# A change to a kernel

A Trainium2 kernel in raw Bass. Each change is traced through the code before it is run; then its result is given, and at the end why.

## The inputs

From the reference program:

~~~python
D_MODEL = 1024
BATCH = 1
SEQ = 512
DEPTH = 2
EPS = 1e-6
MLSTM_HEADS = 4
MLSTM_HEAD_DIM = 128
MLSTM_WIDTH = MLSTM_HEADS * MLSTM_HEAD_DIM
MLSTM_CHUNK = 128
CONV_GROUPS = 4
CONV_CH = D_MODEL // 2
CONV_K = 3
IN0_WIDTH = 4 * MLSTM_WIDTH + 2 * MLSTM_HEADS + 3 * CONV_CH
MIX0_WIDTH = MLSTM_WIDTH + CONV_CH
SB_HEADS = 16
SB_HEAD_DIM = D_MODEL // SB_HEADS
SB_BLOCK = 128
PEER_HEADS = 8
PEER_NKEYS = 128
PEER_EXPERTS = PEER_NKEYS * PEER_NKEYS
PEER_QDIM = 256
PEER_HALF = PEER_QDIM // 2
PEER_TOPK = 16
PEER_TOKEN_BLOCK = 128
kernel_name = "hybrid_mlstm_conv_stickbreak_peer"
_drawn_inputs = setup_inputs
def setup_inputs(seed: int = 0) -> dict:
    key = jax.random.key(seed)
    ks = iter(jax.random.split(key, 40))
    nrm = lambda shape, s: jax.random.normal(next(ks), shape, jnp.float32) * s
    gain = lambda n: 1.0 + 0.02 * jax.random.normal(next(ks), (n,), jnp.float32)
    D = D_MODEL
    inp = {}
    inp["x"] = nrm((BATCH, SEQ, D), 1.0)
    inp["c"] = nrm((BATCH, D), 1.0)
    inp["l0_ada_w"] = nrm((D, 6 * D), 0.2 * D ** -0.5)
    inp["l0_ada_b"] = nrm((6 * D,), 0.01)
    inp["l0_norm_mix"] = gain(D)
    inp["l0_w_in"] = nrm((D, IN0_WIDTH), D ** -0.5)
    inp["l0_b_igate"] = nrm((MLSTM_HEADS,), 0.5)
    inp["l0_b_fgate"] = jnp.linspace(3.0, 6.0, MLSTM_HEADS, dtype=jnp.float32) + nrm((MLSTM_HEADS,), 0.1)
    inp["l0_conv_w"] = nrm((CONV_K, CONV_CH), CONV_K ** -0.5)
    inp["l0_mlstm_norm"] = gain(MLSTM_WIDTH)
    inp["l0_w_out"] = nrm((MIX0_WIDTH, D), MIX0_WIDTH ** -0.5)
    inp["l0_norm_ffn"] = gain(D)
    inp["l0_peer_wq"] = nrm((D, PEER_HEADS * PEER_QDIM), D ** -0.5)
    inp["l0_peer_k1"] = nrm((PEER_NKEYS, PEER_HALF), PEER_HALF ** -0.5)
    inp["l0_peer_k2"] = nrm((PEER_NKEYS, PEER_HALF), PEER_HALF ** -0.5)
    inp["l0_peer_u"] = nrm((PEER_EXPERTS, D), D ** -0.5)
    inp["l0_peer_v"] = nrm((PEER_EXPERTS, D), PEER_HEADS ** -0.5)
    inp["l1_ada_w"] = nrm((D, 6 * D), 0.2 * D ** -0.5)
    inp["l1_ada_b"] = nrm((6 * D,), 0.01)
    inp["l1_norm_mix"] = gain(D)
    inp["l1_w_qkv"] = nrm((D, 3 * D), D ** -0.5)
    inp["l1_q_norm"] = gain(SB_HEAD_DIM)
    inp["l1_k_norm"] = gain(SB_HEAD_DIM)
    inp["l1_w_out"] = nrm((D, D), D ** -0.5)
    inp["l1_norm_ffn"] = gain(D)
    inp["l1_peer_wq"] = nrm((D, PEER_HEADS * PEER_QDIM), D ** -0.5)
    inp["l1_peer_k1"] = nrm((PEER_NKEYS, PEER_HALF), PEER_HALF ** -0.5)
    inp["l1_peer_k2"] = nrm((PEER_NKEYS, PEER_HALF), PEER_HALF ** -0.5)
    inp["l1_peer_u"] = nrm((PEER_EXPERTS, D), D ** -0.5)
    inp["l1_peer_v"] = nrm((PEER_EXPERTS, D), PEER_HEADS ** -0.5)
    return inp
def setup_inputs(seed=0):
    import zlib
    import numpy as np
    out = dict(_drawn_inputs(seed))
    spreads = {}
    factors = {'l0_b_igate': 43.312,
     'l0_mlstm_norm': 2.868,
     'l1_ada_b': 2.75,
     'l1_norm_mix': 3.281,
     'l1_q_norm': 6.577,
     'l1_k_norm': 6.454,
     'l1_norm_ffn': 10.156}
    for name, (base, spread) in spreads.items():
        noise = np.random.default_rng([zlib.crc32(name.encode()), seed]).standard_normal(out[name].shape)
        drawn = base * np.exp(spread * noise) if base else spread * noise
        out[name] = __import__('jax').numpy.asarray(drawn.astype(out[name].dtype))
    for name, factor in factors.items():
        out[name] = (out[name] * factor).astype(out[name].dtype)
    return out
~~~

## The kernel

This version passes the check below. Parts that the changes do not touch are left out, as marked.

~~~python
from contextlib import ExitStack
import concourse.bass as bass
from concourse import mybir
F32 = mybir.dt.float32
F32R = mybir.dt.float32r
BF16 = mybir.dt.bfloat16
U32 = mybir.dt.uint32
ALU = mybir.AluOpType
ACT = mybir.ActivationFunctionType
AX_X = mybir.AxisListType.X
ds = bass.ds
P = 128
SEQ = 512
D = 1024
DC = D // P
EPS = 1e-6
CH = SEQ // P
HEADS = 4
SB_HEADS = 16
HD = D // SB_HEADS
# ... lines 21 to 24 left out
KEPT = 4
A_RING = 4
UNIT = 4
# ... lines 28 to 32 left out
PICKS = PH * TOPK
# ... lines 34 to 38 left out
PIECES = 4
# ... lines 40 to 49 left out
Z_HALF = 96
# ... lines 51 to 60 left out
assert Z_AT < Z_HALF
LOWEST = -3.0e38
PAIRS = ((0, 1, 16), (1, 3, 8), (3, 7, 4), (7, 15, 2), (15, 16, 1))
N_PAIRS = sum((end - first) * w for first, end, w in PAIRS)
PAIR_FROM = [sum((min(a, end) - min(a, first)) * w for first, end, w in PAIRS) for a in range(TOPK)]
# ... lines 66 to 68 left out
NO_SIGN = 0x7FFFFFFF
# ... lines 70 to 85 left out
OUTP = (OUT0, OUT1)
RING = 4
# ... lines 88 to 101 left out
HALF = SEQ // 2
HALF_CH = CH // 2
NORM_COUNTS = {"sq": DC, "acc": DC, "var": 1, "std": 1, "root": 1, "rstd": 1, "y": DC, "hi": DC, "lo": DC}
# ... lines 105 to 107 left out
    return {name: n * layer for name, n in COUNTS.items()}
def normed(tag, name):
    def count(t):
        if t in HALVED:
            return DC + 2 if name in ("sq", "acc") else 2 * NORM_COUNTS[name]
# ... lines 113 to 124 stand in the diff
OUT1_COL = QKV_COL + QKV_DOTS
N_ADA = 10 * DC
ADA_SPARE = 4
OUT_FIRST = 3
DOTS_AHEAD = 3
LATE_ROWS = 4
EVAC = evacuators()
assert len(EVAC) == N_TILES
def emptied(kind, t):
    return EVAC[:t + 1].count(kind)
def build(nc, stream, x_t, c, ada, ada_b, gains, gate_b, conv_w, mnorm, keys, qk_norm, u0, v0, u1, v1, out_t):
# ... lines 136 to 138 left out
    place = [base]
    def sb(name, shape, dt=F32):
        size = mybir.dt.size(dt)
        for n in shape[1:]:
            size *= n
        t = nc.alloc_sbuf_tensor_at(name, shape, dt, offset=place[0])
        place[0] += -(-size // 64) * 64
        assert place[0] <= limit, (name, place[0], limit)
        return t
    ident = sb("ident", [P, P])
    identb = sb("identb", [P, P], BF16)
    ones = sb("ones", [P, P])
    mean = sb("mean", [P, 1])
    root_mean = sb("root_mean", [P, CH])
    halfones = sb("halfones", [P, P])
# ... lines 154 to 159 stand in the diff
    adab = sb("adab", [P, 2, ADA])
    gain = sb("gain", [P, 4, DC])
    scol = sb("scol", [P, 4, DC])
    g1p = sb("g1p", [P, 4, DC])
    gateb = sb("gateb", [HEADS, 2])
# ... lines 165 to 182 left out
    arena = place[0]
    place[0] = h_lo_at
    rowsel_f = sb("rowsel_f", [LOW_ROW + HEADS, HEADS, P])
    place[0] = arena
    KB = 1024
    ada_first = sb("ada_first", [P, DC, 2, D])
    place[0] = arena + 64 * KB
# ... lines 190 to 192 left out
    assert place[0] <= limit
    place[0] = arena
# ... lines 195 to 216 left out
    assert place[0] <= arena + 82 * KB
    place[0] = arena + 82 * KB
    ada_more = sb("ada_more", [P, 2, D])
    qw, den_w = kT, vT
    place[0] = rrow_at
    num_sq = sb("num_sq", [P, 2, SEQ], F32R)
    ones_r = sb("ones_r", [P, P], F32R)
    place[0] = temp_at
# ... lines 225 to 229 left out
    assert place[0] <= temp_at + 3 * HEADS * SEQ * 4
    place[0] = arena
    aq = sb("aq", [P, DC, SEQ])
    ak = sb("ak", [P, DC, SEQ])
    av = sb("av", [P, CH, D])
    work_at = place[0]
    qf = sb("qf", [P, 2, SEQ])
    qsq = sb("qsq", [P, 2, SEQ])
    qrs = sb("qrs", [P, SEQ])
    qsq_hi = sb("qsq_hi", [P, 2, SEQ], F32R)
    qsq_lo = sb("qsq_lo", [P, SEQ], F32R)
# ... lines 241 to 259 stand in the diff
    place[0] = arena
    ada_out = sb("ada_out", [P, ADA_SPARE, D])
    place[0] = arena + 64 * KB
    ada_mid = sb("ada_mid", [P, ADA_SPARE, D])
    place[0] = arena
    sc = sb("sc", [P, N_WQ, CH, NKEYS])
    place[0] = arena
    pick = sb("pick", [P, TOPK, CH * PH, TOPK])
    place[0] = arena + N_WQ * SEQ * 4
# ... lines 269 to 271 left out
    i16 = sb("i16", [P, CH, PH, 2, TOPK], U32)
# ... lines 273 to 276 left out
    topi = sb("topi", [P, CH, PH, TOPK], U32)
# ... lines 278 to 280 left out
    place[0] = arena + N_WQ * SEQ * 4
    pos = sb("pos", [P, 2, CH * PH * TOPK], U32)
    fifteen = sb("fifteen", [P, CH * PH * TOPK], U32)
    i16d = sb("i16d", [P, CH * PH, 2, TOPK])
    place[0] = ranked_end
    assert place[0] <= limit - 4 * SEQ * 4
    place[0] = arena
# ... lines 288 to 293 left out
    place[0] = max(place[0], ranked_end)
    h_rows = sb("h_rows", [P, D])
    row_of = sb("row_of", [P, PICKS], U32)
# ... lines 297 to 299 left out
    assert place[0] <= limit - 4 * DENSE_T * 4 - (limit % 64)
    place[0] = arena
    y_rows = sb("y_rows", [P, DENSE_C, D])
    place[0] = hot_at
    plane = sb("plane", [P, 2, QUAD, 2, NKEYS], F32R)
    gel_at = limit - 4 * DENSE_T * 4 - (limit % 64)
    place[0] = gel_at
    gel = sb("gel", [P, 4, DENSE_T])
    place[0] = arena
    gates = sb("gates", [P, 2, STORED, UNIT, BATCH])
    gin = sb("gin", [P, 2, UNIT, DENSE_T])
    place[0] = arena + 2 * NKEYS * BATCH * 4
    a_hi = sb("a_hi", [P, A_RING, DENSE_T], F32R)
    a_lo = sb("a_lo", [P, A_RING, DENSE_T], F32R)
    assert place[0] <= ranked_end
    place[0] = h_lo_at
    v_rows = sb("v_rows", [P, V_ROWS, D])
    place[0] = h_hi_at
# ... lines 318 to 321 left out
    banks = ctx.enter_context(nc.psum_tensor("banks", [P, RING, SEQ], F32))
    bank = [banks[:, i, :] for i in range(RING)]
    gbank = [ctx.enter_context(nc.psum_tensor(f"gbank{i}", [P, QUAD, 2, NKEYS], F32)) for i in range(2)]
    misc = [gbank[i // 2][:, 2 * (i % 2):2 * (i % 2) + 2].rearrange("p t n e -> p (t n e)") for i in range(4)]
    keys_at = bank[2][:, 0:NKEYS]
    high_part = bank[2][:, NKEYS:]
    posf = gbank[1][:].rearrange("p (n t) m e -> p n (t m e)", n=2)
    sums = [[misc[2], misc[3]], [bank[2], bank[3]], [bank[0], bank[1]]]
    def square_sums_of(tag):
        return bank[3] if tag == "n1" else misc[0]
    sems = {}
    def S(name):
        if name not in sems:
            sems[name] = ctx.enter_context(nc.semaphore(name))
        return sems[name]
    landed = [S(f"landed{i}") for i in range(RING)]
    split_hi, split_lo, tile_done = S("split_hi"), S("split_lo"), S("tile_done")
    emptied_sem = {"a": S("emptied_a"), "d": S("emptied_d")}
    def wait(eng, sem, value):
        if isinstance(value, int) and value <= 0:
            return
# ... lines 343 to 352 stand in the diff
        def load(i, s):
            sp_.dma_start(raw[:, s, :], stream[ds(i * RING + s, 1), :, :].rearrange("a p n -> p (a n)")
                          ).then_inc(landed[s], 16)
        def load_x(q):
            rows = slice(2 * q, 2 * q + 2)
            sp_.dma_start(xT[:, rows, :], x_t[:, rows, :]).then_inc(S(f"x_landed{q}"), 16)
        def load_first_ada(k):
            sp_.dma_start(ada_first[:, k, :, :], ada[0:2 * DC].rearrange("(s k) p n -> k p s n", s=2)[k]
                          ).then_inc(S(f"ada_part{k}"), 16)
        sp_.dma_start(cvec[:], c.partition_broadcast(P)).then_inc(S("c_landed"), 16)
# ... lines 363 to 375 left out
        def load_after(t, off=0):
            sp_.wait_ge(split_lo, t - RING + 1 + off)
            sp_.dma_start(raw[:, t % RING, :], stream[ds(t + off, 1), :, :].rearrange("a p n -> p (a n)")
                          ).then_inc(landed[t % RING], 16)
        def loads(first, end):
            rounds = (end - first) // RING
            with sp_.Fori(0, rounds) as i:
# ... lines 383 to 386 left out
        def load_unit(layer, u):
            past = counted(layer)
            if u >= 2:
                sp_.wait_ge(S("acted"), past["acted"] + UNIT * (u - 1))
            own = ds((u * UNIT - KEPT) % NKEYS, UNIT)
            sp_.dma_start(gates[:, u % 2, :, :, :], g_dram[layer].rearrange("b p e t -> p b e t")[
                :, :, own, :]).then_inc(S(f"unit{u % 2}"), 16)
            if u * UNIT >= KEPT:
                if u == 2:
                    for s in range(4):
                        sp_.wait_ge(S(f"gel_stored{s}"), past["gel_stored"] + 16 * (NKEYS // 4 - 1))
                sp_.dma_start(gin[:, u % 2, :, :], gel_dram[layer].rearrange("e p t -> p e t")[
                    :, own, :]).then_inc(S(f"unit{u % 2}"), 16)
# ... lines 400 to 406 stand in the diff
                     (k_lo[:, m, :], k_lo[:, m, :]))
            for n, pair in enumerate(sides):
                for half, x in enumerate(pair):
                    rows = slice(HD * half, HD * half + HD)
                    sp_.dma_start(stacks[h % 2][rows, n, :].bitcast(F32), x[own, :].bitcast(F32)
                                  ).then_inc(S(f"stacked{h % 2}"), 16)
        done = RING
        for layer in range(2):
            past, v0_ = counted(layer), DENSE[layer] + NKEYS
            if layer:
# ... lines 417 to 419 left out
                for h in range(1, SB_HEADS):
# ... lines 421 to 423 left out
            for s in range(2):
                sp_.wait_ge(S(f"stored{s}"), past[f"stored{s}"] + 16 * PIECES * ((STORED + 1 - s) // 2))
            for s in range(4):
                sp_.wait_ge(S(f"gel_stored{s}"), past["gel_stored"] + 16 * (2 * UNIT // 4))
# ... lines 428 to 435 left out
        sp_.wait_ge(S("out_stored"), 16 * DC)
    @block.gpsimd
    def _(pool):
# ... lines 439 to 446 left out
        for t, v in ((ident, 0.0), (identb, 0.0), (ones, 1.0), (halfones, 1.0), (negtri, -1.0),
                     (masked, MASKED), (causal, 1.0)):
# ... lines 449 to 451 left out
        for t in (ident, identb):
# ... lines 453 to 458 left out
        for t in (negtri, masked):
# ... lines 460 to 469 left out
        def low(t, off=0):
            s = t % RING
            pool.wait_ge(split_hi, t + 1 + off)
            pool.tensor_tensor(w_lo[:, s, :], raw[:, s, :], w_hi[:, s, :].bitcast(F32),
                               ALU.subtract).then_inc(split_lo, 1)
        def lows(first, end):
            wait(pool, split_lo, first)
# ... lines 477 to 482 left out
        def u_fetch(layer, j):
            past = counted(layer)
            wait(pool, S("dotted"), past["dotted"] + j - U_ROWS + 1)
# ... lines 486 to 488 left out
        def v_fetch(layer, j):
            past = counted(layer)
            wait(pool, S("added"), past["added"] + j - V_ROWS + 1)
# ... lines 492 to 494 left out
        def peer(layer):
# ... lines 496 to 507 left out
            for j in range(PICKS):
                v_fetch(layer, j)
                dotted = dot_beside(j - V_ROWS)
                if dotted is not None and dotted + U_ROWS - 1 < PICKS:
# ... lines 512 to 541 stand in the diff
    def _(act):
        def high(t, off=0):
            if t >= N_TILES:
                return
            s = t % RING
            act.wait_ge(landed[s], 16 * (t // RING + 1) + off * (16 // RING))
            wait(act, tile_done, t - RING + 1 + off)
# ... lines 549 to 553 left out
        def square(tag, k, x_ready):
            act.wait_ge(*x_ready)
            wait(act, S("norm_acc"), normed(tag, "acc") + k - 1)
            act.activation(sq[:, k % 2, :], xT[:, k, :], ACT.Square).then_inc(S("norm_sq"), 1)
        def ada_load(n):
            b = n % 4
            wait(act, S("ada_used"), n - 3)
# ... lines 561 to 592 left out
        def row_log():
            act.wait_ge(S("row_abs"), 1)
            act.preload_act_table_set("natural_log_exp_and_others")
            link(act.activation(t1[:], t1[:], ACT.Exp, scale=-1.0))
            act.activation(t1[:], t1[:], ACT.Ln, bias=1.0).then_inc(S("row_ln"), 1)
        def row_exps():
            act.wait_ge(S("row_m"), 1)
            for k in range(CH):
                mp = small[:, 0, k:k + 1]
                act.activation(iwrow[:, k, :], mrow[:, k, :], ACT.Exp, scale=-1.0, bias=mp)
                act.activation(rows[0:HEADS, 1, k, :], mrow[:, k, :], ACT.Exp, scale=-1.0, bias=mp)
                act.activation(small[:, 3, k:k + 1], small[:, 1, k:k + 1], ACT.Exp, scale=-1.0, bias=mp)
            act.activation(rows[0:HEADS, 0], mrow[:], ACT.Copy)
            act.activation(rows[0:HEADS, 2], emrow[:], ACT.Exp, scale=-1.0)
            act.activation(emrow[:], emrow[:], ACT.Exp, scale=-1.0).then_inc(S("row_exp"), 1)
            act.wait_ge(S("r_tp"), 1)
            for k in range(CH):
                last = act.activation(wrow[:, k, :], rrow[:, k, :], ACT.Exp, bias=small[:, 2, k:k + 1])
            last.then_inc(S("row_w"), 1)
        def head_work(h, step, beside=None):
            if step == 0:
# ... lines 614 to 617 left out
                act.activation(pt[:], pt[:], ACT.Exp, scale=-1.0).then_inc(S("d_exp"), 1)
            elif step == 2:
# ... lines 620 to 625 left out
                if beside is not None:
                    high(beside)
            elif step == 3:
# ... lines 629 to 633 left out
        for m in range(N_IN):
# ... lines 635 to 640 left out
            b = bank[t % RING]
# ... lines 642 to 647 left out
            elif which == 0:
                act.activation(qT[:, k, :], b[:], ACT.Copy, scale=float(P) ** -0.5).then_inc(e, 1)
            elif which == 6:
# ... lines 651 to 655 left out
            if m == 2:
                act.activation(rows[:].rearrange("p r c t -> p (r c) t"), ones[0:LOW_ROW + HEADS].unsqueeze(1).to_broadcast(
# ... lines 658 to 664 left out
            if m == ADA_FROM - 1:
                act.wait_ge(S("norm_lo"), normed("n0", "lo") + DC)
# ... lines 667 to 671 left out
        def mixed(h):
            act.wait_ge(S("mix"), h + 1)
            act.activation(h_hi[:, h, :], qT[:, h, :], ACT.Copy).then_inc(S("mix_hi"), 1)
# ... lines 675 to 681 left out
        def half_square(layer, m, half):
            own, tag = slice(half * HALF, half * HALF + HALF), f"f{layer}"
# ... lines 684 to 688 left out
            act.activation(sq[:, m % 2, own], xT[:, m, own], ACT.Square).then_inc(S("norm_sq"), 1)
        def half_root(layer, half):
            own, tag = slice(half * HALF_CH, half * HALF_CH + HALF_CH), f"f{layer}"
            act.wait_ge(S("norm_var"), normed(tag, "var") + half + 1)
            act.activation(root_mean[:, own], root_mean[:, own], ACT.Sqrt).then_inc(S("norm_std"), 1)
        def half_highs(layer, half):
            own, tag = slice(half * HALF, half * HALF + HALF), f"f{layer}"
# ... lines 696 to 722 left out
        def peer(layer):
# ... lines 724 to 731 left out
            for m in range(N_WQ):
# ... lines 733 to 735 left out
                wait(act, S("scores"), past["scores"] + m - 1)
# ... lines 737 to 743 left out
            def u_tile(n, off=0, quads=()):
# ... lines 745 to 749 left out
                wait(act, stored[s], past["gel_stored"] + 16 * (n // 4) + off * 4)
                act.activation(gel[:, s, :], bank[t % 2][:, 0:DENSE_T], ACT.Gelu).then_inc(emptied_sem["a"], 1)
# ... lines 752 to 771 left out
            act.activation(ex[:, 2, :, :], ex[:, 2, :, :], ACT.Exp).then_inc(S("gate_exp"), 1)
# ... lines 773 to 796 left out
            def store_piece(b, i):
                own = slice(i * NKEYS // PIECES, (i + 1) * NKEYS // PIECES)
                act.wait_ge(S("g_out"), past["g_out"] + BATCH_QUADS * (b + 1))
                act.dma_start(g_dram[layer][b][:, own].rearrange("p e t -> p (e t)"),
                              stage[:, b % 2, own, :].rearrange("p e t -> p (e t)")).then_inc(S(f"stored{b % 2}"), 16)
# ... lines 802 to 818 left out
            def gelu_rows(n):
                own = slice(n * Z_HALF, Z_HALF if n == 0 else PICKS)
                act.wait_ge(S("dotted"), past["dotted"] + own.stop)
                act.activation(z[:, own], z[:, own], ACT.Gelu).then_inc(S("z_gel"), 1)
# ... lines 823 to 847 left out
        act.activation(negtri_r[:], negtri[:], ACT.Copy)
# ... lines 849 to 853 left out
        def v_out(k):
            act.wait_ge(S("av_tp"), k + 1)
            act.activation(av[:, :, k * P:(k + 1) * P], misc[k % 2][:].rearrange("p (c n) -> p c n", c=CH),
                           ACT.Copy).then_inc(S("av_out"), 1)
        for m in range(N_QKV):
# ... lines 859 to 861 left out
            if m < 2 * DC:
                wait(act, S("qk_done"), m - 1)
                act.activation(qsq[:, m % 2, :], bank[t % RING][:], ACT.Square)
                act.activation(qsq_hi[:, m % 2, :], bank[t % RING][:], ACT.Square)
                act.activation(qf[:, m % 2, :], bank[t % RING][:], ACT.Copy
                               ).then_inc(emptied_sem["a"], 1)
            else:
                if m < 2 * DC + 2:
                    act.wait_ge(S("qk_done"), m - 1)
                wait(act, S("av_tp"), m - 2 * DC - 1)
                act.activation(qf[:, m % 2, :], bank[t % RING][:], ACT.Copy
# ... lines 873 to 878 left out
                spare_load(ada_mid, QKV_COL, OUT_DOTS, m - 2 * DC + ADA_SPARE)
            elif 2 * DC + 2 <= m < 2 * DC + 6:
                for i in range(2):
                    spare_load(ada_mid, QKV_COL, OUT_DOTS, ADA_SPARE + 2 * (m - 2 * DC - 2) + i)
# ... lines 883 to 911 stand in the diff
        for m in range(DC):
            act.wait_ge(emptied_sem["d"], emptied("d", N_TILES - 1) - DC + m + 1)
            act.dma_start(out_t[:, m, :], xT[:, m, :]).then_inc(S("out_stored"), 16)
    @block.tensor
    def _(pe):
        def tile(t, hi, lo, off=0, ready=None, width=SEQ, more=None):
            b = bank[t % RING]
# ... lines 919 to 922 left out
            for k in range(DC):
# ... lines 924 to 929 left out
                pe.matmul(out, wh, lo(k), start=False, stop=False)
# ... lines 931 to 936 left out
        def u_tile(t, off=0, ready=None):
            pe.wait_ge(split_lo, t + 1 + off)
            pe.wait_ge(emptied_sem["a"], emptied("a", t - 2) + off)
            out = bank[t % 2][:, 0:DENSE_T]
# ... lines 941 to 949 left out
        def v_tile(layer, v):
# ... lines 951 to 957 left out
            hi, lo = w_hi[:, t % RING, :], w_lo[:, t % RING, :]
            for c in range(DENSE_C):
                own = slice(c * P, (c + 1) * P)
                ah, al = a_hi[:, v % A_RING, own], a_lo[:, v % A_RING, own]
                for a, w in ((ah, hi), (al, hi), (ah, lo)):
                    for half in range(2):
                        mm = pe.matmul(sums[c][half][:], a, w[:, half * SEQ:(half + 1) * SEQ],
                                       start=(v == 0 and a is ah and w is hi), stop=(v == NKEYS - 1 and w is lo))
# ... lines 966 to 968 left out
        def turn_sums(layer):
# ... lines 970 to 972 left out
            for k in range(DC):
                if k >= 4:
                    pe.wait_ge(emptied_sem["d"], emptied("d", DENSE[layer] + 2 * NKEYS - DC + k - 4))
                own = slice(k * P, (k + 1) * P)
                for c in range(CH):
                    rows = y_rows[:, c, own] if c < DENSE_C else fetched[:, own]
                    last = pe.transpose(misc[k % 4][:, c * P:(c + 1) * P], rows, ident[:])
                last.then_inc(S("turned"), 1)
        def norm(tag):
            first, out = BY_VECTOR[tag], square_sums_of(tag)
            if first:
                pe.wait_ge(S("norm_acc"), normed(tag, "acc") + first)
                for c in range(CH):
                    pe.matmul(out[:, c:c + 1], acc[:, c * P:(c + 1) * P], mean[:], start=(c == 0), stop=False,
                              skip_group_check=True)
            for k in range(first, DC):
                pe.wait_ge(S("norm_sq"), normed(tag, "sq") + k + 1)
                for c in range(CH):
                    last = pe.matmul(out[:, c:c + 1], sq[:, k % 2, c * P:(c + 1) * P], mean[:],
                                     start=(k == 0 and c == 0), stop=(k == DC - 1), skip_group_check=True)
# ... lines 993 to 996 left out
            for c in range(CH):
                last = pe.matmul(misc[1][:, c * P:(c + 1) * P], root_mean[:, c:c + 1].to_broadcast([P, P]), ident[:],
# ... lines 999 to 1004 left out
        def highs(t, k, first):
            w = slice(k * P, (k + 1) * P)
            pe.matmul(bank[t % RING][:], w_hi[:, t % RING, w], h_hi[:, k, :], start=first, stop=False)
            pe.matmul(bank[t % RING][:], w_lo[:, t % RING, w], h_hi[:, k, :], start=False, stop=False)
        def lows(t, k, last):
            mm = pe.matmul(bank[t % RING][:], w_hi[:, t % RING, k * P:(k + 1) * P], h_lo[:, k, :], start=False,
# ... lines 1011 to 1013 left out
        def ends_and_first(layer):
            tag, ends, t0 = f"f{layer}", OUTP[layer] + N_OUT - 2, WQ[layer]
            def own(half):
                return slice(half * HALF, half * HALF + HALF)
            def product(t, k, w, h, half, start=False, stop=False):
                b = misc[2 + t - ends] if half and t < t0 else bank[t % RING]
                return pe.matmul(b[:, own(half)], w[:, t % RING, k * P:(k + 1) * P], h[:, k, own(half)],
# ... lines 1021 to 1027 left out
            def sums_of(half):
                out, chunks = misc[0], range(half * HALF_CH, half * HALF_CH + HALF_CH)
                pe.wait_ge(S("norm_acc"), normed(tag, "acc") + DC - 1 + 2 * half)
                for c in chunks:
                    pe.matmul(out[:, c:c + 1], acc[:, c * P:(c + 1) * P], mean[:], start=(c == 0), stop=False,
                              skip_group_check=True)
                pe.wait_ge(S("norm_sq"), normed(tag, "sq") + DC + 2 * half)
                for c in chunks:
                    last = pe.matmul(out[:, c:c + 1], sq[:, 1, c * P:(c + 1) * P], mean[:], start=False, stop=True,
                                     skip_group_check=True)
# ... lines 1038 to 1050 left out
            def first_lows(half):
                for t in (t0, t0 + 1):
                    for k in range(DC):
                        if t == t0:
                            pe.wait_ge(S("norm_lo"), normed(tag, "lo") + half * DC + k + 1)
# ... lines 1056 to 1074 left out
        def first_tiles(tag, t0):
# ... lines 1076 to 1081 left out
            for t in (t0, t0 + 1):
                for k in range(DC):
                    if t == t0:
                        pe.wait_ge(S("norm_lo"), normed(tag, "lo") + k + 1)
# ... lines 1086 to 1106 left out
        def head_work(h, step):
            if step == 0:
                wait(pe, S("hm_var"), h)
                wait(pe, S("hm"), h)
# ... lines 1111 to 1151 left out
        def in_tiles():
            late = IN0 + RING - 1
            for k in range(DC):
# ... lines 1155 to 1160 left out
                pe.wait_ge(S("norm_lo"), normed("n0", "lo") + k + 1)
# ... lines 1162 to 1201 left out
        def mixed_low(k):
            if k < HEADS:
                pe.wait_ge(S("mix_lo"), k + 1)
            else:
                pe.wait_ge(S("conv_lo"), k - HEADS + 1)
        def out_tiles():
            for k in [*range(HEADS, DC), *range(HEADS)]:
# ... lines 1209 to 1213 left out
                mixed_low(k)
# ... lines 1215 to 1219 left out
        def peer(layer):
            past = counted(layer)
            def scores(m):
                pe.wait_ge(emptied_sem["a"], emptied("a", WQ[layer] + m))
                wait(pe, S("sc"), past["sc"] + m - 1)
# ... lines 1225 to 1228 left out
            for m in range(N_WQ):
                if m == 0:
                    ends_and_first(layer)
                elif m >= 2:
# ... lines 1233 to 1237 left out
            def turn_h():
                for k in range(DC):
                    out = gbank[1][:].rearrange("p t n e -> p (t n) e")[:, k, :]
                    for n, h in enumerate((h_hi, h_lo)):
# ... lines 1242 to 1280 left out
        def square_sums(m):
            pe.wait_ge(S("half_r"), 1)
            pe.wait_ge(S("qsq_lo"), m + 1)
            wait(pe, S("qk_var"), m - 1)
# ... lines 1285 to 1287 left out
        def turn_v(k):
            pe.wait_ge(emptied_sem["a"], emptied("a", QKV1 + 2 * DC + k))
            wait(pe, S("av_out"), k - 1)
# ... lines 1291 to 1294 left out
        for m in range(N_QKV):
            if m == 0:
                first_tiles("n1", QKV1)
            elif m >= 2:
# ... lines 1299 to 1302 left out
                turn_v(m - 2 * DC - 1)
        turn_v(DC - 1)
        pe.wait_ge(S("neg"), 1)
        pe.wait_ge(S("qk_done"), 2 * DC)
        pe.wait_ge(S("av_out"), DC)
# ... lines 1308 to 1352 stand in the diff
            h_tile(OUT1 + m)
        peer(1)
    @block.vector
    def _(dve):
        links = [0]
# ... lines 1358 to 1383 left out
        def first_lows(t):
            dve.wait_ge(split_hi, t + 1)
            dve.tensor_tensor(w_lo[:, t, :], raw[:, t, :], w_hi[:, t, :].bitcast(F32), ALU.subtract
# ... lines 1387 to 1397 left out
        def norm(tag, n):
# ... lines 1399 to 1402 left out
            for k in range(DC):
                dve.wait_ge(S("norm_y"), normed(tag, "y") + k + 1)
                dve.wait_ge(S("norm_hi"), normed(tag, "hi") + k + 1)
                dve.scalar_tensor_tensor(out=h_lo[:, k, :], in0=hw[:, k, :], scalar=mod[:, l, part + k:part + k + 1],
                                         in1=h_hi[:, k, :].bitcast(F32), op0=ALU.add, op1=ALU.subtract
                                         ).then_inc(S("norm_lo"), 1)
        def x_update(t, m, n, off=0, width=SEQ):
# ... lines 1410 to 1413 left out
            dve.scalar_tensor_tensor(out=x, in0=bank[t % RING][:, 0:width], scalar=g1p[:, n, m:m + 1],
# ... lines 1415 to 1440 left out
        def first_low(k):
            dve.wait_ge(S("norm_hi"), normed("n0", "hi") + k + 1)
            dve.scalar_tensor_tensor(out=h_lo[:, k, :], in0=hw[:, k, :], scalar=mod[:, 0, k:k + 1],
                                     in1=h_hi[:, k, :].bitcast(F32), op0=ALU.add, op1=ALU.subtract
# ... lines 1445 to 1457 left out
        dve.tensor_scalar(t1[:].bitcast(U32), lf[:].bitcast(U32), NO_SIGN, None, ALU.bitwise_and
# ... lines 1459 to 1465 left out
        link(dve.scalar_tensor_tensor(out=scanb[:, 0, :, H:], in0=lf[:], scalar=0.0, in1=t1[:],
                                      op0=ALU.min, op1=ALU.subtract))
# ... lines 1468 to 1510 left out
        def head_work(h, step):
# ... lines 1512 to 1540 left out
            elif step == 2:
# ... lines 1542 to 1546 left out
                dve.tensor_tensor(num_sq[:, 1, :], w1, num_sq[:, 0, :].bitcast(F32), ALU.subtract).then_inc(S("hm_low"), 1)
            else:
# ... lines 1549 to 1552 left out
                if h == HEADS - 1:
                    for k in range(HEADS):
                        dve.wait_ge(S("conv_hi"), k + 1)
                        dve.tensor_tensor(h_lo[:, HEADS + k, :], chT[:, k, :], h_hi[:, HEADS + k, :].bitcast(F32),
                                          ALU.subtract).then_inc(S("conv_lo"), 1)
# ... lines 1558 to 1600 left out
        def half_update(layer, m, half):
            own, t = slice(half * HALF, half * HALF + HALF), OUTP[layer] + m
# ... lines 1603 to 1612 left out
        def half_add(layer, half):
            own = slice(half * HALF, half * HALF + HALF)
# ... lines 1615 to 1617 left out
            dve.tensor_tensor(acc[:, own], acc[:, own], sq[:, 0, own], ALU.add).then_inc(S("norm_acc"), 1)
        def half_mean(layer, half):
            own = slice(half * HALF_CH, half * HALF_CH + HALF_CH)
            dve.wait_ge(S("norm_acc"), normed(f"f{layer}", "acc") + DC + 2 * half)
            dve.tensor_scalar(root_mean[:, own], misc[0][:, own], EPS, None, ALU.add).then_inc(S("norm_var"), 1)
        def half_root(layer, half):
            own = slice(half * HALF_CH, half * HALF_CH + HALF_CH)
            dve.wait_ge(S("norm_std"), normed(f"f{layer}", "std") + half + 1)
            dve.reciprocal(root_mean[:, own], root_mean[:, own]).then_inc(S("norm_root"), 1)
        def half_scaled(layer, half):
            own, tag = slice(half * HALF, half * HALF + HALF), f"f{layer}"
            dve.wait_ge(S("norm_rstd"), normed(tag, "rstd") + half + 1)
            for k in range(DC):
                dve.scalar_tensor_tensor(out=hw[:, k, own], in0=xT[:, k, own], scalar=scol[:, 2 * layer + 1, k:k + 1],
                                         in1=misc[1][:, own], op0=ALU.mult, op1=ALU.mult).then_inc(S("norm_y"), 1)
        def half_low(layer, half, k):
            own, tag = slice(half * HALF, half * HALF + HALF), f"f{layer}"
# ... lines 1635 to 1664 left out
        def peer(layer):
# ... lines 1666 to 1714 left out
            dve.tensor_tensor(ex[:, 2, :, :, :], topv[:], topv[:, :, :, 0:1].to_broadcast([P, CH, PH, TOPK]),
                              ALU.subtract).then_inc(S("gate_arg"), 1)
# ... lines 1717 to 1755 left out
            def low(t, off=0):
                s = t % RING
                dve.wait_ge(split_hi, t + 1 + off)
                dve.tensor_tensor(w_lo[:, s, :], raw[:, s, :], w_hi[:, s, :].bitcast(F32),
                                  ALU.subtract).then_inc(split_lo, 1)
            def one_hots(q):
# ... lines 1762 to 1770 left out
                dve.tensor_tensor(plane[:, q % 2, :, 0, :], hot[:, q % 2, 1].bitcast(F32),
                                  high_part[:, tok].unsqueeze(2).to_broadcast(wide), ALU.mult
# ... lines 1773 to 1786 left out
            def add_row(j):
                if j in (0, Z_HALF):
                    own = slice(j, PICKS if j else Z_HALF)
                    dve.wait_ge(S("z_gel"), past["z_gel"] + (2 if j else 1))
                    link(dve.tensor_tensor(share[:, own], share[:, own], z[:, own], ALU.mult))
# ... lines 1792 to 1814 left out
            def a_low(n, off=0):
                hi, lo = a_hi[:, n % A_RING, :], a_lo[:, n % A_RING, :]
                dve.wait_ge(S("a_hi"), past["a_hi"] + n + 1 + off)
                x = gel[:, n % 4, :] if n < KEPT else gin[:, n // UNIT % 2, n % UNIT, :]
                dve.tensor_tensor(lo, x, hi.bitcast(F32), ALU.subtract
# ... lines 1820 to 1836 left out
            for v in range(NKEYS):
# ... lines 1838 to 1841 left out
                if dot_beside(v) is not None:
# ... lines 1843 to 1872 left out
        def square_low(m):
            dve.wait_ge(emptied_sem["a"], emptied("a", QKV1 + m))
            dve.tensor_tensor(qsq_lo[:], qsq[:, m % 2, :], qsq_hi[:, m % 2, :].bitcast(F32),
                              ALU.subtract).then_inc(S("qsq_lo"), 1)
        square_low(0)
        for m in range(2 * DC):
# ... lines 1879 to 1886 left out
            dve.scalar_tensor_tensor(out=(aq, ak)[which][:, k, :], in0=qf[:, m % 2, :],
                                     scalar=qkn[:, which:which + 1], in1=qrs[:], op0=ALU.mult, op1=ALU.mult
                                     ).then_inc(S("qk_done"), 1)
            dve.wait_ge(S("qk_done"), m + 1)
        for i in range(QKV_DOTS):
            spare_dot(ada_mid, QKV_COL + i, OUT_DOTS + i)
# ... lines 1893 to 1930 stand in the diff
def kernel(**inputs):
    import numpy as np
    import concourse.bacc as bacc
    from concourse.bass_utils import run_bass_kernel_spmd as run
# ... lines 1935 to 1974 left out
~~~

## The check

Each version is built for the chip and then run in the instruction-level simulator with its race detector on. The run must end, and the outputs must be finite and agree with the reference within bounds. A version can fail by a data race, a semaphore race, a deadlock, NaN or inf, wrong values, a read of memory that it has not written, or a refusal by the build. The simulator fills memory that was never written with NaN and refuses most reads of bytes that still belong to an earlier tile.

## Change 1, to the kernel above

~~~diff
--- before.py
+++ after.py
@@ -113,12 +113,15 @@
         return NORM_COUNTS[name]
     return sum(count(t) for t in NORMS[:NORMS.index(tag)])
 LOW_ROW = 32
-KEY_AT = [sum(SEQ - n * P for n in range(j)) for j in range(CH)]
+KEY_AT = [sum(SEQ - n * P for n in range(j + 1, CH)) for j in range(CH)]
 KEPT_KEYS = sum(SEQ - n * P for n in range(CH))
 STACKED = 6 * 16
 STACK_FROM = 21
 def from_key(j):
     return slice(KEY_AT[j], KEY_AT[j] + SEQ - j * P)
+GROUPS = 3
+GROUP_OF = (2, 1, 0, 0)
+GROUP_KEYS = (slice(0, from_key(2).stop), from_key(1), from_key(0))
 OUT_DOTS, V_DOTS, QKV_DOTS = 6, 18, 12
 V_COL = OUT_DOTS
 QKV_COL = V_COL + V_DOTS
@@ -154,6 +157,7 @@
     negtri = sb("negtri", [P, P])
     masked = sb("masked", [P, P], BF16)
     causal = sb("causal", [P, P])
+    rowsel_at = place[0]
     rowsel = sb("rowsel", [LOW_ROW + HEADS, HEADS, P], F32R)
     iota = sb("iota", [P, P])
     mod = sb("mod", [P, 2, ADA])
@@ -241,19 +245,18 @@
     assert place[0] <= arena + 64 * KB
     place[0] = work_at
     sp = sb("sp", [P, 2, KEPT_KEYS])
-    att = sb("att", [P, KEPT_KEYS])
+    att = sb("att", [P, 2, KEPT_KEYS])
     sp_hi = sb("sp_hi", [P, KEPT_KEYS], F32R)
     sp_lo = sb("sp_lo", [P, KEPT_KEYS], F32R)
     stacks = [None, sb("stack1", [P, 3, SEQ], F32R)]
-    place[0] = arena + 80 * KB
+    assert place[0] >= arena + 80 * KB
     stacks[0] = sb("stack0", [P, 3, SEQ], F32R)
-    end_at = arena + 88 * KB
     place[0] = arena
     q_lo = sb("q_lo", [P, DC, SEQ], F32R)
     k_lo = sb("k_lo", [P, DC, SEQ], F32R)
     place[0] = hot_at
     qk_hi = sb("qk_hi", [P, 2, 2, SEQ], F32R)
-    place[0] = end_at
+    place[0] = rowsel_at
     negtri_r = sb("negtri_r", [P, P], F32R)
     negones_r = sb("negones_r", [P, P], F32R)
     half_r = sb("half_r", [P, P], F32R)
@@ -343,10 +346,12 @@
         eng.wait_ge(sem, value)
     def zq(h, j, n):
         b = (bank, misc)[h % 2][min(j, 2)]
-        return b[:, 0:P] if j == 3 else b[:, n * P:]
+        return b[:, P:2 * P] if j == 3 else b[:, n * P:]
+    def zgroup(h, g):
+        b = (bank, misc)[h % 2][2 - g]
+        return b[:] if g == 2 else b[:, P:]
     def obank(h):
         return (bank, misc)[h % 2][3]
-    together = (1, 2, 4, 4)
     block = ctx.enter_context(nc.Block())
     @block.sync
     def _(sp_):
@@ -400,7 +405,7 @@
         def stack_head(h):
             m, own = h // 2, slice(HD * (h % 2), HD * (h % 2) + HD)
             sp_.wait_ge(S("qk_lo"), 2 * m + 2)
-            wait(sp_, S("z"), CH * (h - 1))
+            wait(sp_, S("z"), GROUPS * (h - 1))
             if h == 1:
                 sp_.wait_ge(S("ada_used"), 4 * DC + OUT1_COL)
             sides = ((qk_hi[:, m % 2, 0, :], q_lo[:, m, :]), (qk_hi[:, m % 2, 1, :], qk_hi[:, m % 2, 1, :]),
@@ -512,30 +517,32 @@
                     u_fetch(layer, dotted + U_ROWS - 1)
         lows(RING, DENSE0 + U_EARLY + LOW_AHEAD)
         peer(0)
-        def split_heads(m):
+        def split_side(m, n):
             pool.wait_ge(S("qk_done"), DC + m + 1)
             for half in range(2):
                 wait(pool, S(f"stacked{half}"), STACKED * (m - 1))
-            for n, x in enumerate((aq, ak)):
-                pool.tensor_copy(qk_hi[:, m % 2, n, :], x[:, m, :]).then_inc(S("qk_hi"), 1)
-            for n, (lo, x) in enumerate(((q_lo, aq), (k_lo, ak))):
-                pool.wait_ge(S("qk_hi"), 2 * m + n + 1)
-                pool.tensor_tensor(lo[:, m, :], x[:, m, :], qk_hi[:, m % 2, n, :].bitcast(F32), ALU.subtract
-                                   ).then_inc(S("qk_lo"), 1)
+            x, lo = ((aq, q_lo), (ak, k_lo))[n]
+            pool.tensor_copy(qk_hi[:, m % 2, n, :], x[:, m, :]).then_inc(S("qk_hi"), 1)
+            pool.wait_ge(S("qk_hi"), 2 * m + n + 1)
+            pool.tensor_tensor(lo[:, m, :], x[:, m, :], qk_hi[:, m % 2, n, :].bitcast(F32), ALU.subtract
+                               ).then_inc(S("qk_lo"), 1)
+        def split_heads(m):
+            for n in range(2):
+                split_side(m, n)
         lows(DENSE0 + 2 * NKEYS, QKV1 + 13)
         split_heads(0)
         lows(QKV1 + 13, QKV1 + 17)
         split_heads(1)
         lows(QKV1 + 17, OUT1 + LEAD)
         def stick_highs(h):
-            wait(pool, S("logw"), CH * h)
-            for j in range(CH):
-                pool.wait_ge(S("sp"), CH * h + j + 1)
-                pool.tensor_copy(sp_hi[:, from_key(j)], sp[:, h % 2, from_key(j)]).then_inc(S("sp_hi"), 1)
+            for g, own in enumerate(GROUP_KEYS):
+                wait(pool, S("logw"), GROUPS * (h - 1) + g + 1 if h else 0)
+                pool.wait_ge(S("sp"), GROUPS * h + g + 1)
+                pool.tensor_copy(sp_hi[:, own], sp[:, h % 2, own]).then_inc(S("sp_hi"), 1)
         for h in range(SB_HEADS):
             stick_highs(h)
-            if h % 2 == 0 and h // 2 + 2 < DC:
-                split_heads(h // 2 + 2)
+            if h // 2 + 2 < DC:
+                split_side(h // 2 + 2, h % 2)
         lows(OUT1 + LEAD, DENSE1 + U_EARLY + LOW_AHEAD)
         peer(1)
     @block.scalar
@@ -883,29 +890,30 @@
         v_out(DC - 1)
         act.preload_act_table_set("natural_log_exp_and_others")
         def sticks(h):
-            for j in range(CH):
-                act.wait_ge(S("z_abs"), CH * h + j + 1)
-                zs = sp[:, h % 2, from_key(j)]
+            for g, own in enumerate(GROUP_KEYS):
+                act.wait_ge(S("z_abs"), GROUPS * h + g + 1)
+                zs = sp[:, h % 2, own]
                 act.activation(zs, zs, ACT.Exp, scale=-1.0).then_inc(S("z_exp"), 1)
-                act.wait_ge(S("z_exp"), CH * h + j + 1)
+                act.wait_ge(S("z_exp"), GROUPS * h + g + 1)
                 act.activation(zs, zs, ACT.Ln, bias=1.0).then_inc(S("z_ln"), 1)
         def weights(h):
-            for j in range(CH):
-                act.wait_ge(S("logw"), CH * h + together[j])
-                wait(act, S("att_out"), h)
-                act.activation(att[:, from_key(j)], zq(h, j, j), ACT.Exp).then_inc(S("att"), 1)
+            wait(act, S("att_out"), h - 1)
+            for g, own in enumerate(GROUP_KEYS):
+                act.wait_ge(S("logw"), GROUPS * h + g + 1)
+                act.activation(att[:, h % 2, own], zgroup(h, g), ACT.Exp).then_inc(S("att"), 1)
         def mixed(h):
             o = HD * (h % 2)
             act.wait_ge(S("att_out"), h + 1)
             act.activation(h_hi[o:o + HD, h // 2, :], obank(h)[o:o + HD, :], ACT.Copy
                            ).then_inc(S("o_hi"), 1)
-        sticks(0)
         for h in range(SB_HEADS):
-            if h + 1 < SB_HEADS:
-                sticks(h + 1)
-            if h:
-                mixed(h - 1)
-            weights(h)
+            sticks(h)
+            if h >= 1:
+                weights(h - 1)
+            if h >= 2:
+                mixed(h - 2)
+        weights(SB_HEADS - 1)
+        mixed(SB_HEADS - 2)
         mixed(SB_HEADS - 1)
         projected_out(1)
         peer(1)
@@ -1308,45 +1316,53 @@
         def logits(h):
             q, k_hi, k_lo_ = (stacks[h % 2][:, n, :] for n in range(3))
             pe.wait_ge(S(f"stacked{h % 2}"), STACKED * (h // 2 + 1))
-            for j in range(CH):
-                if 2 <= h and j < 3:
-                    pe.wait_ge(S("att"), CH * (h - 2) + together[j])
+            for j in (3, 2, 1, 0):
+                if h >= 2 and j != 2:
+                    pe.wait_ge(S("att"), GROUPS * (h - 2) + GROUP_OF[j] + 1)
                 for k in (k_hi, k_lo_):
-                    pe.matmul(zq(h, j, j), k[:, j * P:(j + 1) * P], q[:, j * P:], start=(j < 3 and k is k_hi),
+                    pe.matmul(zq(h, j, j), k[:, j * P:(j + 1) * P], q[:, j * P:], start=(j != 2 and k is k_hi),
                               stop=False, skip_group_check=True)
-                last = pe.matmul(zq(h, j, j)[:, 0:P], identb[:], masked[:], start=False, stop=True,
-                                 skip_group_check=True)
-                if j != 2:
-                    last.then_inc(S("z"), 2 if j == 3 else 1)
+                if j == 2:
+                    both = [P, 2, P]
+                    diag = zgroup(h, 0)[:, 0:2 * P].rearrange("p (j t) -> p j t", j=2)
+                    pe.matmul(diag, identb[:], masked[:].unsqueeze(1).to_broadcast(both), start=False, stop=True,
+                              skip_group_check=True).then_inc(S("z"), 1)
+                elif j < 2:
+                    pe.matmul(zq(h, j, j)[:, 0:P], identb[:], masked[:], start=False, stop=True,
+                              skip_group_check=True).then_inc(S("z"), 1)
         def log_weights(h):
-            pe.wait_ge(S("sp_hi"), CH * (h + 1))
-            pe.wait_ge(S("sp_lo"), CH * (h + 1))
-            for j in range(CH):
+            pe.wait_ge(S("sp"), GROUPS * (h + 1))
+            for n in (3, 2, 1, 0):
+                if n != 2:
+                    pe.wait_ge(S("sp_hi"), GROUPS * h + GROUP_OF[n] + 1)
                 for part_ in (sp_hi, sp_lo):
-                    last = pe.matmul(zq(h, j, j), negtri_r[:], part_[:, from_key(j)], start=False, stop=True,
+                    if n != 2 and part_ is sp_lo:
+                        pe.wait_ge(S("sp_lo"), GROUPS * h + GROUP_OF[n] + 1)
+                    last = pe.matmul(zq(h, n, n), negtri_r[:], part_[:, from_key(n)], start=False, stop=True,
                                      skip_group_check=True)
-                    for n in range(j + 1, CH):
+                    for j in range(n):
                         last = pe.matmul(zq(h, j, n), negones_r[:], part_[:, from_key(n)], start=False,
                                          stop=True, skip_group_check=True)
-                if j != 2:
-                    last.then_inc(S("logw"), 2 if j == 3 else 1)
+                if n != 3:
+                    last.then_inc(S("logw"), 1)
         def weighted(h):
             both = slice(P * (h // 2), P * (h // 2) + P)
             if h >= 2:
                 pe.wait_ge(S("o_hi"), h - 1)
                 pe.wait_ge(S("o_lo"), h - 1)
+            pe.wait_ge(S("att"), GROUPS * (h + 1))
             for j in range(CH):
-                pe.wait_ge(S("att"), CH * h + j + 1)
-                last = pe.matmul(obank(h)[:, j * P:], av[:, j, both], att[:, from_key(j)],
+                last = pe.matmul(obank(h)[:, j * P:], av[:, j, both], att[:, h % 2, from_key(j)],
                                  start=(j == 0), stop=(j == CH - 1), skip_group_check=True)
             last.then_inc(S("att_out"), 1)
-        logits(0)
+        for h in range(2):
+            logits(h)
         for h in range(SB_HEADS):
-            if h + 1 < SB_HEADS:
-                logits(h + 1)
+            log_weights(h)
             if h:
                 weighted(h - 1)
-            log_weights(h)
+            if h + 2 < SB_HEADS:
+                logits(h + 2)
         weighted(SB_HEADS - 1)
         pe.wait_ge(S("o_lo"), SB_HEADS)
         for m in range(N_OUT - 2):
@@ -1893,38 +1909,36 @@
         dve.wait_ge(S("ada_used"), 4 * DC + OUT1_COL)
         link(biased(2 * DC, OUT1_COL))
         dve.tensor_scalar(g1p[:, 2, :], mod[:, 1, 2 * DC:3 * DC], 1.0, None, ALU.add)
+        def sizes(h):
+            wait(dve, S("sp_lo"), GROUPS * (h - 1))
+            for g, own in enumerate(GROUP_KEYS):
+                dve.wait_ge(S("z"), GROUPS * h + g + 1)
+                dve.tensor_scalar(sp[:, h % 2, own].bitcast(U32), zgroup(h, g).bitcast(U32),
+                                  NO_SIGN, None, ALU.bitwise_and).then_inc(S("z_abs"), 1)
         def sticks(h):
-            if h >= 2:
-                dve.wait_ge(S("sp_lo"), CH * (h - 1))
-            for j in range(CH):
-                dve.wait_ge(S("z"), CH * h + together[j])
-                dve.tensor_scalar(sp[:, h % 2, from_key(j)].bitcast(U32), zq(h, j, j).bitcast(U32),
-                                  NO_SIGN, None, ALU.bitwise_and).then_inc(S("z_abs"), 1)
-            for j in range(CH):
-                dve.wait_ge(S("z_ln"), CH * h + j + 1)
-                dve.scalar_tensor_tensor(out=sp[:, h % 2, from_key(j)], in0=zq(h, j, j), scalar=0.0,
-                                         in1=sp[:, h % 2, from_key(j)], op0=ALU.max, op1=ALU.add
+            for g, own in enumerate(GROUP_KEYS):
+                dve.wait_ge(S("z_ln"), GROUPS * h + g + 1)
+                dve.scalar_tensor_tensor(out=sp[:, h % 2, own], in0=zgroup(h, g), scalar=0.0,
+                                         in1=sp[:, h % 2, own], op0=ALU.max, op1=ALU.add
                                          ).then_inc(S("sp"), 1)
         def stick_lows(h):
-            for j in range(CH):
-                dve.wait_ge(S("sp_hi"), CH * h + j + 1)
-                dve.tensor_tensor(sp_lo[:, from_key(j)], sp[:, h % 2, from_key(j)], sp_hi[:, from_key(j)].bitcast(F32),
+            for g, own in enumerate(GROUP_KEYS):
+                dve.wait_ge(S("sp_hi"), GROUPS * h + g + 1)
+                dve.tensor_tensor(sp_lo[:, own], sp[:, h % 2, own], sp_hi[:, own].bitcast(F32),
                                   ALU.subtract).then_inc(S("sp_lo"), 1)
         def mixed_low(h):
             o = HD * (h % 2)
             dve.wait_ge(S("o_hi"), h + 1)
             dve.tensor_tensor(h_lo[o:o + HD, h // 2, :], obank(h)[o:o + HD, :],
                               h_hi[o:o + HD, h // 2, :].bitcast(F32), ALU.subtract).then_inc(S("o_lo"), 1)
-        sticks(0)
-        stick_lows(0)
         for h in range(SB_HEADS):
-            if h + 1 < SB_HEADS:
-                sticks(h + 1)
-            if h:
-                mixed_low(h - 1)
-            if h + 1 < SB_HEADS:
-                stick_lows(h + 1)
-        mixed_low(SB_HEADS - 1)
+            sizes(h)
+            if h >= 3:
+                mixed_low(h - 3)
+            sticks(h)
+            stick_lows(h)
+        for h in range(SB_HEADS - 3, SB_HEADS):
+            mixed_low(h)
         output(1)
         peer(1)
     ctx.close()
~~~

### Trace

1. Hunks in order.
- `KEY_AT` reversed to [768, 384, 128, 0]; `GROUPS=3`, `GROUP_OF=(2,1,0,0)`, `GROUP_KEYS` = 0:384, 384:768, 768:1280.
- `rowsel_at` recorded.
- `att` double-buffered; `stack0` follows `stack1`; `negtri_r`, `negones_r`, `half_r` move to `rowsel_at`.
- `zq` for j=3 becomes bank 2, columns 128:256; `zgroup` added; `together` removed.
- `stack_head` waits `z` ≥ 3(h−1).
- Pool: `split_side`; `stick_highs` per group, per-group `logw` wait.
- ACT: groups; order `sticks(h)`, `weights(h-1)`, `mixed(h-2)`.
- PE: `logits` order 3,2,1,0; `log_weights` by key chunk n; loop reordered.
- DVE: `sizes` split off; `mixed_low(h-3)`.

2. Do the moved constants fit? `rowsel` is [36, 4, 128] F32R, 2048 bytes per partition; three [P,P] tiles take 1536, so `iota` is untouched. `negtri_r` is written by `act.activation(negtri_r[:], negtri[:], ACT.Copy)` after ACT's `peer(0)`; the readers of `rowsel` and the writers of the other two are left out.

3. Arena space. `aq`, `ak`, `av` take 16 KB each, so `work_at` = arena+48 KB. `sp` 10240, `att` 10240, `sp_hi` 5120, `sp_lo` 5120, `stack1` 6144: 36864 bytes, ending at arena+84 KB, and the assert ≥ 80 KB holds. `stack0` spans 84–90 KB; before, the constants ended at 89.5 KB. `limit` is left out, growth is 512 bytes. `ada_mid` spans 64–80 KB; `stack1` now 78–84 KB overlaps it, guarded by the `h == 1` wait on `ada_used`. `att` (58–68 KB) and `sp_hi` (68–73 KB) overlap it too: DVE waits `ada_used` before `sizes(0)`, and every write of `att`, `sp_hi`, `sp_lo` follows `z_abs`→`z_ln`→`sp`. `stack0` clears `ada_mid`; `ada_more` at 82–90 KB is a layer-0 buffer whose uses are left out.

4. PSUM layout and written-bits in `logits`. j=3: bank 2, 128:256, `start=True`; j=2: `b[:, 256:]`, no start, bits cleared by j=3's start, so the first write overwrites. `zgroup(h,0)` = 128:512 matches `sp` 0:384 (chunk 3 then chunk 2). `diag` = 128:384 is the diagonal of 3 and of 2; `masked` broadcast gives 256 moving columns, a bf16 operand with step 0 in a middle dim, which stays within the partition. j=1 bank 1 128:, j=0 bank 0 whole, each with start. In `log_weights`, `zq(h,j,n)` for j<n: n=3, j=2 gives `b[:, 384:]`, 128 columns against `from_key(3)`, 128 wide. Shapes agree, and every write there accumulates on set bits.

5. Counts per head: `z` at j=2,1,0 is 3; `logw` at n=2,1,0 is 3. When `logw`=3h+1, bank 2 is complete (n=3, n=2); n=1 finishes bank 1; n=0 bank 0. ACT reads bank 2 while PE writes banks 1 and 0: distinct banks. Matmuls complete in program order per the Trainium skill's PSUM page.

6. DVE reads of z against PE writes: `log_weights(h)` first waits `sp` ≥ 3(h+1), so all DVE reads of the three banks are over. `logits(h+2)` overwrites banks of head h: waits `att` ≥ 3h+1 for j=3 (covers j=2), 3h+2 for j=1, 3h+3 for j=0. Closed by those waits.

7. Can the loops deadlock? PE: logits 0, 1, logw 0, logits 2, logw 1, weighted 0, logits 3, … `logits(2)` needs `att` of head 0; ACT does `sticks(0)`, `sticks(1)`, `weights(0)`. `sticks(1)` needs DVE `sizes(1)`, after `stick_lows(0)` (needs `sp_hi` 0, pool, no `logw` wait at h=0) and `z` of head 1, issued before `logw(0)`. Fine. General h: DVE `sizes(h)` needs `logits(h)`, issued after `logw(h-2)` and `weighted(h-3)`, needing `att(h-2)`. ACT runs `weights(h-2)` after `sticks(h-1)`, before `sticks(h)`: no cycle. `mixed_low(h-3)` needs `o_hi` ≥ h−2, ACT `mixed(h-3)` in trip h−1, which needs `weighted(h-3)`. `weighted(h-3)` needs `o_lo` ≥ h−4, `mixed_low(h-5)` in DVE trip h−2, earlier. `weighted(h-1)` in PE trip h needs `mixed_low(h-3)`, DVE trip h, before `sticks(h)`, which `logw(h)` already needed. Tail: `weighted(15)` needs `o_lo` ≥ 14, `mixed_low(13)`, first of the tail; ACT `mixed(13)` in trip 15 needs `weighted(13)` from PE trip 14. Resolved.

8. Pool against stacking. `split_side(m,0)` after `stick_highs(2m-4)`, side 1 after `stick_highs(2m-3)`. For m=2: side 0 waits both `stacked` ≥ 96, heads 0, 1 loaded; fine. `stack_head(4)` needs `qk_lo` ≥ 6, after `stick_highs(1)`, which needs `logw(0)` and `sp(1)`; `logits(4)` comes in PE trip 2. m=3 side 0 after `stick_highs(2)` waits `stacked` ≥ 192: head 3 needs `z` ≥ 6, already met. `stick_highs(2)` needs `logw(1)`, after `logits(2)`, needing `stack_head(2)`: `z` ≥ 3, `qk_lo` ≥ 4. Increments keep the order 2m+n+1. `stack_head(h)` overwrites the stack read by `logits(h-2)`: `z` ≥ 3(h−1) covers it. SP's interleaved weight loads are left out.

9. Does `sp_hi` get overwritten early? `stick_highs(h)` group g waits `logw` ≥ 3(h−1)+g+1. Group 0 (chunks 3, 2) is read only in n=3 and n=2, done at the first increment; group 1 in n=1; group 2 in n=0. DVE's read of `sp_hi` in `stick_lows(h-1)` precedes the group's `sp_lo` matmuls, and so its `logw` increment, through the `sp_lo` wait. `sp_lo` written in `stick_lows(h)` after `sp_hi` ≥ 3h+g+1, itself behind that `logw` wait. For n=2 no wait is issued, but n=3 waited the same group for both parts.

10. `sp[:, h%2]` reuse: `sizes(h)` waits `sp_lo` ≥ 3(h−1), covering DVE's and, through `sp_hi`, pool's reads of head h−2. DVE same-engine read in `stick_lows` after `sticks`: ordered by `sp`→`sp_hi`.

11. `att` slot: `weights(h)` waits `att_out` ≥ h−1, `weighted(h-2)` done; same slot covered. `weighted(h)` waits all three `att`. `obank(h)`: rewrite waits `o_hi`, `o_lo` ≥ h−1; DVE reads after ACT through `o_hi`.

12. ACT and DVE on one z bank? ACT `weights(h)` follows `logw`, after all `sp(h)`; DVE `sizes(h+2)` follows `z`, after `att`. Separated. At h=0, 1, first use of `misc` banks is behind the `av_out` wait before the loop.

13. Semaphore waits against later increments: each semaphore here has one producer engine in order, and `stacked` values are full multiples of 96 with the next load gated by `z`. Pool's wait on `stacked` ≥ 96(m−1): side 0 of m runs after `stick_highs(2m-4)`; heads 2m load only after `qk_lo` ≥ 2m+2, so no excess mixes in.

14. Weighing. No deadlock, count mismatch or unordered access shows in the printed lines. The riskiest new access is pool's per-group overwrite of `sp_hi`, closed by `wait(pool, S("logw"), GROUPS * (h - 1) + g + 1 if h else 0)`. Remaining doubt lies in the broadcast moving operand and in the overlaps with `rowsel` and `ada_more`. The version is expected to pass.

Verdict before the run: it passes the check (chance of passing: 77 in 100).

### Result

The version passed the check. It also gave the right result on a Trainium2 chip.

## Why change 1 passed

A near version failed with a data race:

~~~text
PsumBankConflict: PSUM bank conflict (core 0): PE WRITE(banks) and the earlier DVE READ(banks) both use PSUM bank 1, partitions 0-31, and nothing orders them: the earlier instruction is DVE instruction #2274 and engine PE is only synchronized with DVE instructions through #2273.
[cut]
~~~

From that version to this one:

~~~diff
--- before.py
+++ after.py
@@ -1332,4 +1332,5 @@
                               skip_group_check=True).then_inc(S("z"), 1)
         def log_weights(h):
+            pe.wait_ge(S("sp"), GROUPS * (h + 1))
             for n in (3, 2, 1, 0):
                 if n != 2:
~~~

The tightest place is the start of `log_weights(h)`. The loop now runs by key chunk, and its first trip, n=3, writes all three z banks: `zq(h, n, n)` lies in bank 2, and `for j in range(n)` adds `negones_r` products into banks 0, 1 and 2. DVE's `sticks(h)` reads those banks as `in0=zgroup(h, g)`: bank 2, then 1, then 0.

The old `pe.wait_ge(S("sp_hi"), CH * (h + 1))` covered every such read through Pool. The new `sp_hi` wait at n=3 is 3h+1, which implies only `sp` ≥ 3h+1, the read of bank 2. `pe.wait_ge(S("sp"), GROUPS * (h + 1))` restores the order: all three reads end before the first write.

The near version lacks that line. The message has PE synchronized through #2273, likely the group 0 read, while #2274, likely the group 1 read, uses bank 1. `banks` means an even head, likely head 0.

The rule is in the message and in the Trainium skill's "PSUM — Partial Sum Buffer": two engines on one bank and quadrant must be ordered, here by a semaphore; if they use it at the same time, the chip raises a collision error and reads may be wrong. On a chip the near version (no chip run of it is shown) could also take `max` of logits that PE has already changed.

The trace in hindsight. Step 6 decided it, citing the `sp` ≥ 3(h+1) wait, though step 14 ranked the `sp_hi` overwrite as riskiest instead.

Step 13 names the wrong load: "heads 2m load only after `qk_lo` ≥ 2m+2, so no excess mixes in". After 96(m−1) the next loads are heads 2m−2 and 2m−1. Their `z` waits follow `logits(2m-4)` and `logits(2m-3)`, which each waited for 96(m−1) on their own semaphore.

Steps 2, 3 and 8 rested on left-out lines: the readers of `rowsel`, the uses of `ada_more`, SP's loads. Step 3's "growth is 512 bytes" holds only against the old place of the constants: `ada_more` already ends at arena+90 KB under the same `limit` assert in `sb`, so `stack0` needs no new space. The check found no race at those overlaps, and the broadcast `masked` operand built and gave the right result on the chip.

To carry over. When a wait on a whole head is split into per-group waits and the matmul loop is reordered, list every PSUM bank the first matmuls write, and check that each other engine's read of those banks is still covered, including reads the old wait covered only through a chain.
